# A change to a kernel

A Trainium2 kernel in raw Bass. Each change is traced through the code before it is run; then its result is given, and at the end why.

## The inputs

From the reference program:

~~~python
D_MODEL = 1024
BATCH = 1
SEQ = 256
DEPTH = 2
D_CONV = D_MODEL
CONV_GROUPS = 8
SHORT_CONV_K = 3
D_RNN = D_MODEL
RNN_HEADS = 4
RNN_HEAD_DIM = D_RNN // RNN_HEADS
RNN_CONV_K = 4
LRU_C = 8.0
N_BRANCH = 2
D_FF = 2816
D_IN = 3 * D_CONV + 2 * D_RNN + N_BRANCH * D_MODEL
SPLITS = (D_CONV, 2 * D_CONV, 3 * D_CONV, 3 * D_CONV + D_RNN, 3 * D_CONV + 2 * D_RNN)
ALPHA = (2.0 * DEPTH) ** 0.25
BETA = (8.0 * DEPTH) ** -0.25
LN_EPS = 1e-5
CTX_LEN = 256
GRID_W = 64
NORM_EPS = 1e-6
HY_WIDTH = 1024
HY_SHORT = 3
HY_EMB = 33
HY_BANDS = (HY_EMB - 1) // 2
HY_HIDDEN = 64
HY_TARGET = 1e-2
HY_SHORT_DECAY_PCT = 0.3
HY_LONG_DECAY_PCT = 1.5
ATT_HEADS = 8
ATT_KV_HEADS = 2
HEAD_DIM = 128
ATT_WIDTH = ATT_HEADS * HEAD_DIM
Q_BLOCK = 128
ROPE_THETA = 10000.0
EVEN_MIX = HY_WIDTH + ATT_WIDTH
EVEN_SPLITS = (3 * HY_WIDTH, HY_WIDTH, ATT_WIDTH, ATT_KV_HEADS * HEAD_DIM, ATT_KV_HEADS * HEAD_DIM, ATT_WIDTH)
EVEN_IN = sum(EVEN_SPLITS)
ML_HEADS = 8
ML_QK = 128
ML_V = 256
def setup_inputs(seed=0):
    out = dict(first_inputs(seed))
    for name, value in second_inputs(seed + 1).items():
        if name != "x":
            out[name + "_2"] = value
    return out
def setup_inputs(seed=0):
    import zlib
    import numpy as np
    out = dict(_drawn_inputs(seed))
    spreads = {}
    factors = {'b_merge': 4.488,
     'rc_b': 3.362,
     'rg_b': 8.0,
     'g_pre_2': 3.146,
     'g_post_2': 3.855,
     'e_conv_b_2': 5.447,
     'e_filt_freq_2': 8.0,
     'e_q_norm_2': 8.0,
     'e_k_norm_2': 8.0,
     'o_conv_b_2': 60.568,
     'o_head_norm_2': 23.979}
    for name, (base, spread) in spreads.items():
        noise = np.random.default_rng([zlib.crc32(name.encode()), seed]).standard_normal(out[name].shape)
        drawn = base * np.exp(spread * noise) if base else spread * noise
        out[name] = jnp.asarray(drawn.astype(out[name].dtype))
    for name, factor in factors.items():
        out[name] = (out[name] * factor).astype(out[name].dtype)
    return out
~~~

## The kernel

This version passes the check below. Parts that the changes do not touch are left out, as marked.

~~~python
from contextlib import ExitStack
import concourse.bass as bass
import numpy as np
from concourse import mybir
F32 = mybir.dt.float32
I32 = mybir.dt.int32
F32R = mybir.dt.float32r
ACT = mybir.ActivationFunctionType
ALU = mybir.AluOpType
P = 128
D = 1024
KT = D // P
SEQ = 256
RT = SEQ // P
DEPTH = 2
D_FF = 2816
FT = D_FF // P
FJ = FT // 2
HEADS = 4
LRU_C = 8.0
ALPHA = (2.0 * DEPTH) ** 0.25
LN_EPS = 1e-5
BLK = KT * 512
HALF = BLK // 2
RING = 3
HI = 3
W2_UNITS = 2 * FT
W2_BLOCKS = -(-W2_UNITS // KT)
UP_HALVES = 2 * FJ
DOWN_HALVES = W2_UNITS // 4
assert W2_UNITS % 4 == 0
LCOL = {}
# ... lines 33 to 37 left out
LCOLS = _at
TWO_PI = 2.0 * np.pi
MAGIC = 1.5 * 2.0 ** 23
PI_BELOW = 3.1415925
TWO_PI_PARTS = (6.28125, 0.0019350051879882812, float(np.float32(TWO_PI - 6.28125 - 0.0019350051879882812)))
ROWS = 2 * SEQ
GRID_W = 64
NORM_EPS = 1e-6
HY_EMB, HY_HIDDEN = 33, 64
HY_TARGET, HY_SHORT_DECAY, HY_LONG_DECAY = 1e-2, 0.3, 1.5
Q_HEADS, KV_HEADS, HD = 8, 2, 128
ROPE_THETA = 10000.0
ML_HEADS, ML_V = 8, 256
HYC = 13
MLC = 10
MASKED = 1e30
# ... lines 54 to 60 left out
CR = {}
# ... lines 62 to 65 left out
CRCOLS = _at
HYW = 4 * 512 + 256
FILTCOLS = SEQ + 2 * HY_HIDDEN + 2 * D + 4
def layer_blocks():
    up = lambda f: [(("up", f, j), 2) for j in range(FJ)]
    down = lambda f: [(("down", f, q), 2 if 2 * q + 1 < DOWN_HALVES else 1) for q in range(W2_BLOCKS)]
    mix = []
    for h in range(HEADS):
        mix += [(("cv", h), 2), (("xb", h), 2)]
    mix += [(("yg", 2), 2), (("rg",), 2)]
    mix += [(("yg", q), 2) for q in (0, 1, 3, 4, 5)]
    mix += [((k, q), 2) for k in ("oc", "or", "wo") for q in range(2)]
    return up(0) + down(0) + mix + up(1) + down(1)
L_BLOCKS = len(layer_blocks())
def number_blocks():
    block, half, n, h = {}, {}, 0, 0
    for l in range(DEPTH):
        for key, halves in layer_blocks():
            block[(l,) + key] = n
            n += 1
            for side in range(halves):
                half[(l,) + key + (side,)] = h
                h += 1
    return block, half, h
BLOCK_OF, HALF_OF, HALVES = number_blocks()
def plan_layer(last):
    uses, count, pair = {}, [0] * 8, [0]
    def pair_use(*key):
        for side in range(2):
            bank = 2 * pair[0] + side
            uses[key + (side,)] = (bank, count[bank])
            count[bank] += 1
        pair[0] ^= 1
    def turn_use(n):
        for bank in range(4):
            uses["turn", n, bank] = (bank, count[bank])
            count[bank] += 1
    def row_use(n):
        for r in range(RT):
            uses["y", n, r] = (4 + 2 * r, count[4 + 2 * r])
            count[4 + 2 * r] += 1
# ... lines 107 to 130 left out
def in_turn(*keyed):
    uses, count = {}, [0] * 8
    for *key, bank in keyed:
        uses[tuple(key)] = (bank, count[bank])
        count[bank] += 1
    return uses
def plan_banks():
# ... lines 138 to 141 left out
    segments = {
# ... lines 143 to 145 left out
        "even": (1, in_turn(
            ("f1", 1), ("f2", 2), *[("f3", t, q, 4 * t + q) for t in range(2) for q in range(4)],
            *[("pre", k, k) for k in range(KT)], ("fn", 0),
            *[("sp", p, h, (2 * p + h) % 8) for p in range(5) for h in range(2)],
            *[("gg", w, h, 4 + 2 * w + h) for w in range(2) for h in range(2)],
        )),
# ... lines 152 to 166 left out
    for name, (times, uses) in segments.items():
        per = [sum(b == bank for bank, _ in uses.values()) for b in range(8)]
        table[name] = {key: (bank, count[bank] + n, per[bank]) for key, (bank, n) in uses.items()}
        count = [c + times * p for c, p in zip(count, per)]
    return table
def build(nc, weights, cols, lnrows, consts, cols2, hy_consts, filt, gate_w, ctx_rows, x, out):
    plan = plan_banks()
    n_blocks = weights.shape[0]
    with ExitStack() as ctx:
        def sb(name, shape, dt=F32):
            return ctx.enter_context(nc.sbuf_tensor(name, shape, dt))
        def sem(name):
            return ctx.enter_context(nc.semaphore(name))
        at = [ctx.enter_context(nc.sbuf_tensor("floor", [P, 8], F32)) and 16544]
        def place(name, shape, dt=F32, offset=None):
            if offset is None:
                offset = at[0]
                at[0] += -(-4 * int(np.prod(shape[1:])) // 32) * 32
            return nc.alloc_sbuf_tensor_at(name, shape, dt, offset=offset)
        ring_at = at[0]
        ring = place("ring", [P, RING, KT, 512])
        w_lo = place("w_lo", [P, RING, BLK], F32R, ring_at)
        xrow_at = at[0]
        xrow = place("xrow", [P, 4, D])
        at[0] += 4 * 2 * HALF
        w_hi = place("w_hi", [P, HI, HALF], F32R, xrow_at + 4 * RT * D)
        xt_at = at[0]
        xt = place("xt", [P, KT, 512])
# ... lines 195 to 226 left out
        def part(n, *dims):
            view = arena[:, top[0]:top[0] + n]
            top[0] += n
            if len(dims) == 2:
                view = view.rearrange("p (a b) -> p a b", a=dims[0])
            return view
# ... lines 233 to 285 left out
        hy_w1 = filt_sb[0:HY_EMB, SEQ:SEQ + HY_HIDDEN]
        hy_w2 = filt_sb[0:HY_HIDDEN, SEQ + HY_HIDDEN:SEQ + 2 * HY_HIDDEN]
        hy_w3 = filt_sb[0:HY_HIDDEN, SEQ + 2 * HY_HIDDEN:FILTCOLS - 4]
        hyf = filt_sb[:, FILTCOLS - 4:FILTCOLS]
        top[0] = 0
        mt2 = part(2 * KT * SEQ, 2 * KT, SEQ)
        diag2 = arena[:, 0:4 * P].rearrange("p (r n) -> p r n", r=4)
        gw = part(2 * KT * 64).rearrange("p (g k n) -> p g k n", g=2, k=KT)
        g_i, g_b, g_c, g_m, g_t, g_u = (part(ROWS) for _ in range(6))
        c_t = part(4 * 64, 4, 64)
        em_t = part(RT * 64, RT, 64)
        ml_c = part(MLC + 8 + 4)
        q_pad = part(SEQ + 2)
        k_pad = part(2 * (SEQ + 2), 2, SEQ + 2)
        q_ml = part(SEQ)
        k_ml = part(ROWS)
        v_ml = part(4 * (ML_V + 1), 4, ML_V + 1)
        dec = part(2 * 4 * SEQ).rearrange("p (d k t) -> p d k t", d=2, k=4)
        dmask = part(2 * SEQ, 2, SEQ)
        p_ml = part(2 * 4 * SEQ).rearrange("p (d k t) -> p d k t", d=2, k=4)
        o_ml = part(RT * ML_V, RT, ML_V)
        h_ml = part(RT * ML_V, RT, ML_V)
        z_ml = part(2 * SEQ, 2, SEQ)
        t_ml = part(ROWS)
        den = part(32)
        banks = ctx.enter_context(nc.psum_tensor("banks", [P, 8, 512], F32))
        yacc = banks[:, 4:8, :].rearrange("p (r h) n -> p r (h n)", r=RT)
        wt_in = [sem(f"wt_in{s}") for s in range(RING)]
        wt_begun = sem("wt_begun")
        full = [sem(f"full{b}") for b in range(8)]
        free = [sem(f"free{b}") for b in range(8)]
        x_in = sem("x_in")
        c_in = sem("c_in")
        ready = sem("ready")
        row_in = sem("row_in")
        norm_done = sem("norm_done")
        xrow_done = sem("xrow_done")
        xc_done = sem("xc_done")
        gate_done = sem("gate_done")
        m2_done = sem("m2_done")
        root_done = sem("root_done")
        hg_done = sem("hg_done")
        x_hi_done = sem("x_hi_done")
        x_split = sem("x_split")
        w_hi_done = sem("w_hi_done")
        w_lo_done = sem("w_lo_done")
        w_used = sem("w_used")
        m_done = sem("m_done")
        names = ("ctx_in", "hy_in", "gw_in", "cond_done", "diag_done", "ssq_done", "zz_done", "gain_done",
                 "sin_in", "sin_out", "f_done", "abs_in", "abs_out", "conv_done", "copied", "th_done", "hg_in",
                 "prod_done", "mix_done", "sq_done", "root2", "kn_done", "k_done", "qg_done", "rope_done", "row_ok",
                 "p_done", "pn_done", "post_ss", "post_done", "gates_done", "rows_done", "hc_done", "qk_conv", "qk_th",
                 "qk_done", "dm_done", "dec_done", "pml_done", "den_in", "ml_th", "ml_ss_in", "ml_ss", "hn_done",
                 "ut_done", "gate_exp", "gate_ab", "ct_in", "em_in", "t_done", "even_free")
        S2 = {name: sem(name) for name in names}
        sp_exp = sem("sp_exp")
        sp_abs = sem("sp_abs")
        out_done = sem("out_done")
        block = ctx.enter_context(nc.Block())
        def uses_before(i, key):
            if key[0] == "layer":
                bank, n, _ = plan["layer", i][key[1:]]
                return bank, n
            bank, n, per = plan[key[0]][key[1:]]
            return bank, (i * per + n if per else n)
        def take(pe, i, *key):
            bank, n = uses_before(i, key)
            pe.wait_ge(free[bank], n + 1)
            return bank
        def filled(eng, i, *key):
            bank, n = uses_before(i, key)
            eng.wait_ge(full[bank], n + 1)
            return bank
        def released(eng, i, *key):
            bank, n = uses_before(i, key)
            eng.wait_ge(free[bank], n + 2)
        half_keys = {h: key for key, h in HALF_OF.items()}
        row_halves = [h for h, key in half_keys.items() if key[1] in ("down", "wo")]
        def ends_rows(key):
            kind, (q, side) = key[1], key[-2:]
            return (kind == "down" and 2 * q + side == DOWN_HALVES - 1) or (kind == "wo" and q == 1 and side == 1)
        row_counts = {}
        for h in row_halves:
            row_counts[h] = len(row_counts) + 1 - sum(ends_rows(half_keys[g]) for g in row_counts)
        def half_views(h):
            key = half_keys[h]
            slot, side = BLOCK_OF[key[:-1]] % RING, key[-1]
            if key[1] in ("down", "wo"):
                return (ring[:, slot, 4 * side:4 * side + 4, :],
                        w_hi[:, h % HI].rearrange("p (k n) -> p k n", k=4),
                        w_lo[:, slot, side * HALF:(side + 1) * HALF].rearrange("p (k n) -> p k n", k=4))
            if key[1] == "rg":
                return (ring[:, slot].rearrange("p k n -> p (k n)")[:, side * HALF:(side + 1) * HALF],
                        w_hi[:, h % HI], w_lo[:, slot, side * HALF:(side + 1) * HALF])
            return (ring[:, slot, :, side * SEQ:(side + 1) * SEQ],
                    w_hi[:, h % HI].rearrange("p (k n) -> p k n", k=KT),
                    w_lo[:, slot].rearrange("p (k n) -> p k n", k=KT)[:, :, side * SEQ:(side + 1) * SEQ])
        def half_used(eng, h):
            l, kind, *rest, side = half_keys[h]
            if ends_rows(half_keys[h]):
                n = 1 if kind == "wo" else 2 * rest[0]
                filled(eng, l, "layer", "y", n, RT - 1)
            elif kind in ("down", "wo"):
                eng.wait_ge(w_used, row_counts[h])
            elif kind == "rg":
                filled(eng, l, "layer", "rg", HEADS - 1, side)
            else:
                filled(eng, l, "layer", kind, *rest, side)
        block_ends = {}
        for h, key in half_keys.items():
            block_ends[BLOCK_OF[key[:-1]]] = h
        def block_used(eng, n):
            if n in block_ends:
                half_used(eng, block_ends[n])
            else:
                eng.wait_ge(wt_begun, n - DEPTH * L_BLOCKS + 2)
        @block.sync
        def _(sp):
            sp.dma_start(xrow[:, 0:RT, :], x.rearrange("o (r p) d -> p (o r) d", p=P)).then_inc(x_in, 16)
            sp.dma_start(cr[:], consts).then_inc(c_in, 16)
            sp.dma_start(c2[:], cols2).then_inc(c_in, 16)
            sp.dma_start(colsb[:], cols).then_inc(c_in, 16)
            for n in range(n_blocks):
                if n >= RING:
                    block_used(sp, n - RING)
                sp.dma_start(ring[:, n % RING], weights[n].rearrange("p (k n) -> p k n", k=KT)).then_inc(
                    wt_in[n % RING], 16)
            sp.wait_ge(S2["post_done"], 8 + 4)
            sp.dma_start(out.rearrange("o (r p) d -> p (o r) d", p=P), xrow[:, 0:RT, :]).then_inc(out_done, 16)
            sp.wait_ge(out_done, 16)
        @block.gpsimd
        def _(pool):
            nc.gpsimd.memset(cv_pad[:], 0.0).then_inc(ready, 1)
            nc.gpsimd.memset(xr_pad[:], 0.0).then_inc(ready, 1)
            for s in free:
                pool.sem_inc(s, 1)
            pool.wait_ge(x_in, 16)
            pool.sem_inc(xrow_done, 1)
            for l in range(DEPTH):
                for n in range(3):
                    for i in range(2):
                        pool.dma_start(bcast[:, i, :], lnrows[l * 6 + 2 * n + i:l * 6 + 2 * n + i + 1, :]
                                       .to_broadcast([P, D])).then_inc(row_in, 16)
                    pool.wait_ge(row_in, l * 96 + 32 * n + 32)
                    for r in range(RT):
                        pool.wait_ge(norm_done, l * 6 + RT * n + r + 1)
                        nc.gpsimd.tensor_tensor(xrow[:, r, :], z[:, r, :], bcast[:, 0, :], ALU.mult)
                        nc.gpsimd.drain()
                        nc.gpsimd.tensor_tensor(xrow[:, r, :], xrow[:, r, :], bcast[:, 1, :],
                                                ALU.add).then_inc(xrow_done, 1)
                    nc.gpsimd.drain()
            pool.wait_ge(norm_done, 6 * DEPTH)
            pool.dma_start(hyw[:], hy_consts[:, 0:HYW]).then_inc(S2["hy_in"], 16)
            pool.dma_start(window[:].rearrange("p a b -> p (a b)"), hy_consts[:, HYW:HYW + 2 * D])\
                .then_inc(S2["hy_in"], 16)
            pool.dma_start(filt_sb[0:HY_HIDDEN, :], filt).then_inc(S2["hy_in"], 16)
            half_used(pool, max(h for h in range(HALVES) if h % HI == 0))
            pool.dma_start(xrow[:, RT:2 * RT, :], ctx_rows.rearrange("o (r p) d -> p (o r) d", p=P)).then_inc(
                S2["ctx_in"], 16)
            pool.wait_ge(S2["post_done"], 8)
            pool.dma_start(gw[:].rearrange("p g k n -> p (g k n)"), gate_w).then_inc(S2["gw_in"], 16)
        @block.tensor
        def _(pe):
            def begun(first, mm):
                if first:
                    mm.then_inc(wt_begun, 1)
            def hi_ready(h):
                pe.wait_ge(w_hi_done, h + 1)
            def lo_ready(h):
                pe.wait_ge(w_lo_done, h + 1)
# ... lines 456 to 472 left out
            def pair(l, x_h, x_l, *key):
                for side in range(2):
                    columns_half(l, x_h, x_l, *key, side)
            def gates(l):
                his, los = zip(*(half_views(HALF_OF[l, "rg", side])[1:] for side in range(2)))
                for h in range(HEADS):
                    pe.wait_ge(xc_done, l * HEADS + h + 1)
                    for gate in range(2):
                        b = take(pe, l, "layer", "rg", h, gate)
                        if h == 0:
                            hi_ready(HALF_OF[l, "rg", gate])
                            lo_ready(HALF_OF[l, "rg", gate])
                        for j in range(2):
                            out = banks[:, b, j * SEQ:(j + 1) * SEQ]
# ... lines 487 to 493 left out
            def turn(l, n):
                for r in range(RT):
                    pe.wait_ge(norm_done, l * 6 + RT * n + r + 1)
                    for b in range(4):
                        if r == 0:
                            take(pe, l, "layer", "turn", n, b)
                        for k in (2 * b, 2 * b + 1):
                            mm = nc.tensor.transpose(
                                banks[:, b, (k % 2) * SEQ + r * P:(k % 2) * SEQ + (r + 1) * P],
                                z[:, r, k * P:(k + 1) * P], ident)
                        if r == RT - 1:
                            mm.then_inc(full[b], 1)
            def rows_half(l, src_hi, src_lo, kind, *key, depth, ready):
# ... lines 507 to 509 left out
                _, hi, lo = half_views(h)
                n = 1 if kind == "wo" else 2 * key[0]
                for low, parts in ((False, ((src_hi, hi), (src_lo, hi))), (True, ((src_hi, lo),))):
                    (lo_ready if low else hi_ready)(h)
                    for r in range(RT):
                        for u in range(4):
                            half, k = (u0 + u) // depth, (u0 + u) % depth
                            if half == 0 and r == 0 and not low:
                                ready(k)
                            for p, (g, w) in enumerate(parts):
                                mm = nc.tensor.matmul(yacc[:, r, half * 512:(half + 1) * 512],
                                                      g[:, k, r * P:(r + 1) * P], w[:, u, :],
                                                      start=k == 0 and p == 0 and not low,
                                                      stop=k == depth - 1 and low)
                        if low and u0 + 4 == 2 * depth:
                            mm.then_inc(full[4 + 2 * r], 1)
                if u0 + 4 < 2 * depth:
                    mm.then_inc(w_used, 1)
            def take_rows(l, n):
                for r in range(RT):
                    take(pe, l, "layer", "y", n, r)
            def ffn(l, f):
                pe.wait_ge(x_split, l * 3 + (0, 2)[f] + 1)
                for j in range(FJ):
                    pair(l, x_hi, x_lo, "up", f, j)
                take_rows(l, 2 * f)
                def product_ready(k):
                    if k % 2 == 0:
                        released(pe, l, "layer", "up", f, k // 2, 1)
                for q in range(DOWN_HALVES):
                    rows_half(l, gt_hi, gt_lo, "down", f, q // 2, q % 2, depth=FT, ready=product_ready)
            pe.wait_ge(c_in, 48)
            pe.wait_ge(x_in, 16)
            for b in range(4):
                pe.wait_ge(free[b], 1)
            for r in range(RT):
                for k in range(KT):
                    mm = nc.tensor.transpose(banks[:, k // 2, (k % 2) * SEQ + r * P:(k % 2) * SEQ + (r + 1) * P],
                                             xrow[:, r, k * P:(k + 1) * P], ident)
                    if r == RT - 1 and k % 2:
                        mm.then_inc(full[k // 2], 1)
            for l in range(DEPTH):
# ... lines 552 to 554 left out
                for h in range(HEADS):
                    pair(l, x_hi, x_lo, "cv", h)
                    pair(l, x_hi, x_lo, "xb", h)
                pair(l, x_hi, x_lo, "yg", 2)
                gates(l)
                for q in (0, 1, 3, 4, 5):
                    pair(l, x_hi, x_lo, "yg", q)
                pe.wait_ge(S2["ut_done"], l * HEADS + HEADS)
                for q in range(2):
                    pair(l, ut_hi, ut_lo, "oc", q)
                pe.wait_ge(hg_done, l + 1)
                for q in range(2):
                    pair(l, hg_hi, hg_lo, "or", q)
                take_rows(l, 1)
                def merged_ready(k):
                    if k % 2 == 0:
                        pe.wait_ge(m_done, l * 4 + k // 2 + 1)
                for q in range(4):
                    rows_half(l, mt_hi, mt_lo, "wo", q // 2, q % 2, depth=KT, ready=merged_ready)
                turn(l, 1)
                ffn(l, 1)
                if l < DEPTH - 1:
                    turn(l, 2)
            at = [DEPTH * L_BLOCKS]
            def arrived():
                n = at[0]
                at[0] += 1
                pe.wait_ge(wt_in[n % RING], 16 * (n // RING + 1))
                return n % RING
            def group(out, pairs, done=None, first=False):
                for n, (lhs, rhs) in enumerate(pairs):
                    mm = nc.tensor.matmul(out, lhs, rhs, start=n == 0, stop=n == len(pairs) - 1)
                    begun(first and n == 0, mm)
                if done is not None:
                    mm.then_inc(full[done], 1)
                return mm
            def tile_t(s, t, cols_n=ROWS):
                return [(ring[:, s, k, t * P:(t + 1) * P], xt[:, k, 0:cols_n]) for k in range(KT)]
            def tile_r(s, c0, c1, r):
                return [(xt[:, k, r * P:(r + 1) * P], ring[:, s, k, c0:c1]) for k in range(KT)]
            def turn_all(seg, src, layer):
                pe.wait_ge(S2["zz_done"], 4 * layer + 4)
                for k in range(KT):
                    take(pe, 0, seg, "pre", k)
                    for r in range(4):
                        mm = nc.tensor.matmul(banks[:, k, r * P:(r + 1) * P], xrow[:, r, k * P:(k + 1) * P],
                                              src[:, r, :], start=True, stop=True)
                    mm.then_inc(full[k], 1)
            pe.wait_ge(S2["cond_done"], 1)
            def modulation(i):
                b = take(pe, i, "mod", "mod")
                def turn_rows(u):
                    released(pe, i, "mod", "row", u)
                    for t in range(4 * u, 4 * u + 4):
                        mm = group(banks[:, b, 2 * t:2 * t + 2], [(mod_rows[:, t * P:(t + 1) * P], ident[0:2, 0:2])])
                    return mm
                for u in range(4):
                    s = arrived()
                    row = take(pe, i, "mod", "row", u)
                    group(banks[0:2, row, :], [(cond[:, k, :], ring[:, s, k, :]) for k in range(KT)], done=row,
                          first=True)
                    if u:
# ... lines 617 to 639 left out
            for p, (table, k0, src) in enumerate(((dft_c, 0, f_sum), (dft_n, 0, f_sum), (dft_c, 1, f_sum),
                                                  (dft_s, 0, f_dif), (dft_s, 1, f_dif))):
                for h in range(2):
                    b = take(pe, 0, "even", "sp", p, h)
                    group(banks[:, b, :], [(table[:, t, k0 * P:(k0 + 1) * P], src[:, t, h * 512:(h + 1) * 512])
                                           for t in range(2)], done=b)
# ... lines 646 to 652 left out
            def long_conv(i):
                pe.wait_ge(S2["prod_done"], i + 1)
                b = take(pe, i, "hyena", "hc")
                for w in range(2):
                    mm = group(banks[:, b, w * SEQ:(w + 1) * SEQ],
                               [(prod[:, p // 2, p % 2, w, :], idft[:, p, :]) for p in range(4)])
                mm.then_inc(full[b], 1)
            for i in range(KT):
                s = arrived()
                for t, key in enumerate((("x", 0), ("x", 1), ("x", 2), ("g",))):
                    b = take(pe, i, "hyena", *key)
                    group(banks[:, b, :], tile_t(s, t), done=b, first=t == 0)
                    if t == 0 and i:
                        long_conv(i - 1)
                pe.wait_ge(S2["hg_in"], i + 1)
# ... lines 668 to 698 left out
            def project(i, s, t, half=None):
                key = (("q", 0), ("q", 1), ("g", 0), ("g", 1))[t]
                b = take(pe, i, "heads", *key) if not half else plan["heads"][key][0]
                c0, c1 = (0, ROWS) if half is None else (half * SEQ, (half + 1) * SEQ)
                group(banks[:, b, c0:c1], [(ring[:, s, k, t * P:(t + 1) * P], xt[:, k, c0:c1]) for k in range(KT)],
                      done=b if half != 0 else None, first=t == 0 and not half)
            s = arrived()
            project(0, s, 0)
            for i in range(Q_HEADS // 2):
                for a in range(2):
# ... lines 709 to 719 left out
                    if a == 0:
                        project(i, s, 1)
                    else:
                        project(i, s, 3, 1)
                        if more:
                            s = arrived()
                    pe.wait_ge(S2["rope_done"], 2 * i + a + 1)
                    for r in range(4):
                        keys = k_t[:, kv, 0:ROWS] if r < RT else k_t[:, kv, SEQ:ROWS]
                        b = take(pe, i, "heads", "s", a, r)
                        group(banks[:, b, 0:keys.shape[-1]], [(q_sb[:, a, r * P:(r + 1) * P], keys)], done=b)
                        if r % 2:
                            if a == 0 and r == 1:
                                project(i, s, 2)
                            elif a == 0:
                                project(i, s, 3, 0)
                            elif more:
                                project(i + 1, s, 0, r // 2)
                            pe.wait_ge(S2["pn_done"], 8 * i + 4 * a + r + 1)
                            for j in ((0, 1) if r == 1 else (2,)):
                                b = take(pe, i, "heads", "pt", a, j)
                                for kt in range(2):
                                    for rr in range(2):
                                        src = p_sb[:, rr, (2 * j + kt) * P:(2 * j + kt + 1) * P] if j < 2 else \
                                            p_sb[:, rr, kt * P:(kt + 1) * P]
                                        c0 = kt * SEQ + rr * P
# ... lines 746 to 756 left out
            def out_rows(seg, src, tiles, key):
                for h in range(2):
                    bs = [take(pe, 0, seg, "y", *key(h, r)) for r in range(tiles)]
                    for half_k in range(2):
                        s = arrived()
                        for r in range(tiles):
                            for k in range(KT):
                                kk = KT * half_k + k
                                mm = nc.tensor.matmul(banks[:, bs[r], :], src[:, kk, r * P:(r + 1) * P], ring[:, s, k, :],
                                                      start=kk == 0, stop=kk == 2 * KT - 1)
                                begun(r == 0 and k == 0, mm)
                            if half_k:
                                mm.then_inc(full[bs[r]], 1)
# ... lines 770 to 781 left out
            def queries_keys(i):
                s = arrived()
                b = take(pe, i, "ml", "q")
                group(banks[:, b, 0:SEQ], tile_t(s, 0, SEQ), done=b, first=True)
                b = take(pe, i, "ml", "k")
                group(banks[:, b, :], tile_t(s, 1), done=b)
                return s
            def values(i, s):
                for t in range(2):
                    b = take(pe, i, "ml", "v", t)
                    for r in (2 * t, 2 * t + 1):
                        mm = group(banks[:, b, (r % 2) * 256:(r % 2 + 1) * 256], tile_r(s, 256, 512, r))
                    mm.then_inc(full[b], 1)
# ... lines 795 to 805 left out
            for i in range(ML_HEADS):
# ... lines 807 to 831 left out
                for d in range(2):
                    pe.wait_ge(S2["pml_done"], 4 * i + 2 * d + 2)
                    for r in range(RT):
                        b = take(pe, i, "ml", "n", d, r)
                        own = [2 + j for j in range(2) if (j <= r if d == 0 else j >= r)]
                        group(banks[:, b, 0:ML_V + 1],
                              [(p_ml[:, d, kt, r * P:(r + 1) * P], v_ml[:, (kt + 2) % 4, :]) for kt in [0, 1] + own],
# ... lines 839 to 846 left out
                                                 h_ml[:, r, t * P:(t + 1) * P], ident)
                mm.then_inc(full[b], 1)
            pe.wait_ge(S2["t_done"], 2 * ML_HEADS)
            out_rows("odd_y", mt2, RT, lambda h, r: (r, h))
        @block.scalar
        def _(act):
            def turned(l, n):
                lc = colsb[:, l * LCOLS:(l + 1) * LCOLS]
                for b in (0, 2):
                    filled(act, l, "layer", "turn", n, b)
                    for k in (2 * b, 2 * b + 1):
                        g0 = LCOL["ln_g"] + 8 * n + k
                        b0 = LCOL["ln_b"] + 8 * n + k
                        last = nc.scalar.activation(xs[:, k, :], banks[:, b, (k % 2) * SEQ:(k % 2 + 1) * SEQ],
                                                    ACT.Identity, scale=lc[:, g0:g0 + 1],
                                                    bias=lc[:, b0:b0 + 1])
                    last.then_inc(free[b], 1)
                    features_hi(b)
            def features_hi(b):
                nc.scalar.drain()
                nc.scalar.activation(x_hi[:, 2 * b:2 * b + 2, :], xs[:, 2 * b:2 * b + 2, :], ACT.Copy)\
                    .then_inc(x_hi_done, 1)
            def weights_hi(h):
                if h >= HALVES:
                    return
                key = half_keys[h]
                n = BLOCK_OF[key[:-1]]
                if key[-1] == 0:
                    act.wait_ge(wt_in[n % RING], 16 * (n // RING + 1))
                if h >= HI:
                    half_used(act, h - HI)
                raw, hi, _ = half_views(h)
                nc.scalar.activation(hi, raw, ACT.Copy).then_inc(w_hi_done, 1)
            def after(l, *key):
                weights_hi(HALF_OF[(l,) + key] + HI)
            def ffn(l, f):
                for j in range(FJ):
                    after(l, "up", f, j, 0)
                    b = filled(act, l, "layer", "up", f, j, 0)
                    if j >= 2:
                        released(act, l, "layer", "up", f, j - 2, 1)
                    nc.scalar.activation(sg[:, j % 2, :], banks[:, b, :], ACT.Silu).then_inc(free[b], 1)
                    after(l, "up", f, j, 1)
                for q in range(DOWN_HALVES):
                    after(l, "down", f, q // 2, q % 2)
            for b in (0, 2):
                act.wait_ge(full[b], 1)
                for k in (2 * b, 2 * b + 1):
                    last = nc.scalar.activation(xs[:, k, :], banks[:, b, (k % 2) * SEQ:(k % 2 + 1) * SEQ],
                                                ACT.Copy)
                last.then_inc(free[b], 1)
                features_hi(b)
            for h in range(HI):
                weights_hi(h)
            act.wait_ge(sp_abs, 1)
            nc.scalar.activation(small[:, 16:32], small[:, 0:16], ACT.Exp).then_inc(sp_exp, 1)
            for l in range(DEPTH):
# ... lines 904 to 921 left out
                def merge_gate(q, side):
                    b = filled(act, l, "layer", "yg", q, side)
                    k = 4 * (q % 2) + 2 * side
                    for j in range(2):
                        kk = 8 * (q // 2 - 1) + k + j
                        last = nc.scalar.activation(th_g[:, kk, :], banks[:, b, j * SEQ:(j + 1) * SEQ],
                                                    ACT.Tanh, scale=0.5, bias=half_m[:, kk:kk + 1])
                    last.then_inc(free[b], 1)
# ... lines 930 to 932 left out
                for h in range(HEADS):
                    for gate, th in ((0, th_i), (1, th_r)):
                        if h == HEADS - 1:
                            after(l, "rg", gate)
                        b = filled(act, l, "layer", "rg", h, gate)
                        for j in range(2):
                            k = 2 * h + j
# ... lines 940 to 963 left out
                for q in (3, 4, 5):
                    for side in range(2):
                        after(l, "yg", q, side)
                        merge_gate(q, side)
                for kind in ("oc", "or", "wo"):
                    for q in range(2):
                        for side in range(2):
# ... lines 971 to 975 left out
            A = nc.scalar
            def copy(dst, src, then=None, func=ACT.Copy, **kw):
                x = A.activation(dst, src, func, **kw)
                if then is not None:
                    x.then_inc(then, 1)
            act.wait_ge(c_in, 48)
# ... lines 982 to 987 left out
            def modulation(i):
                for u in range(4):
                    b = filled(act, i, "mod", "row", u)
                    copy(mod_rows[:, u * 512:(u + 1) * 512], banks[0:2, b, :], free[b])
            def sine(n):
                act.wait_ge(S2["sin_in"], n + 1)
                copy(z512[0:HY_HIDDEN, n, 0:SEQ], z512[0:HY_HIDDEN, n, SEQ:512], S2["sin_out"], ACT.Sin)
# ... lines 995 to 1000 left out
            def pre(seg, layer):
                for k in range(0, KT, 2):
                    b = filled(act, 0, seg, "pre", k)
                    for w in range(2):
                        x = A.activation(xt[:, k, w * SEQ:(w + 1) * SEQ], banks[:, b, w * SEQ:(w + 1) * SEQ],
                                         ACT.Identity, scale=gain[:, layer, k, w:w + 1], bias=mod[:, layer, k, w:w + 1])
                    x.then_inc(free[b], 1)
# ... lines 1008 to 1011 left out
            for p in range(5):
                for h in range(2):
                    b = filled(act, 0, "even", "sp", p, h)
                    copy(spec[:, p, h * 512:(h + 1) * 512], banks[:, b, :], free[b])
            for w in range(2):
# ... lines 1017 to 1065 left out
            def post(seg, tiles, key, layer):
                for r in range(tiles):
                    for h in range(2):
                        b = filled(act, 0, seg, "y", *key(h, r))
                        copy(q_j, banks[:, b, :], S2["post_ss"], ACT.Square, accum_out=rs[:, 16 + 2 * r + h:17 + 2 * r + h])
                        A.drain()
# ... lines 1072 to 1132 left out
        def _(dve):
            v = nc.vector
            def turned(l, n):
                lc = colsb[:, l * LCOLS:(l + 1) * LCOLS]
                for b in (1, 3):
                    filled(dve, l, "layer", "turn", n, b)
                    for k in (2 * b, 2 * b + 1):
                        g0 = LCOL["ln_g"] + 8 * n + k
                        b0 = LCOL["ln_b"] + 8 * n + k
                        last = v.tensor_scalar(xs[:, k, :], banks[:, b, (k % 2) * SEQ:(k % 2 + 1) * SEQ],
                                               lc[:, g0:g0 + 1], lc[:, b0:b0 + 1], ALU.mult,
                                               ALU.add)
                    last.then_inc(free[b], 1)
                features_split(l * 3 + n + 1)
            def features_lo(b):
                return v.tensor_tensor(x_lo[:, 2 * b:2 * b + 2, :], xs[:, 2 * b:2 * b + 2, :],
                                       x_hi[:, 2 * b:2 * b + 2, :].bitcast(F32), ALU.subtract)
            def features_split(n):
                v.drain()
                for b in (1, 3):
                    v.tensor_copy(x_hi[:, 2 * b:2 * b + 2, :], xs[:, 2 * b:2 * b + 2, :])
                v.drain()
                for b in (1, 3):
                    features_lo(b)
                for j, b in enumerate((0, 2)):
                    dve.wait_ge(x_hi_done, 2 * n + j + 1)
                    last = features_lo(b)
                last.then_inc(x_split, 1)
            def weights_lo(h):
                if h >= HALVES:
                    return
                dve.wait_ge(w_hi_done, h + 1)
                raw, hi, lo = half_views(h)
                v.tensor_tensor(lo, raw, hi.bitcast(F32), ALU.subtract).then_inc(w_lo_done, 1)
            def after(l, *key):
                weights_lo(HALF_OF[(l,) + key] + HI)
            def rsqrt(dst, var, tmp):
                v.tensor_scalar(dst.bitcast(I32), var.bitcast(I32), -0.5, float(0x5F3759DF), ALU.mult, ALU.add)
                for _ in range(3):
                    v.drain()
                    v.tensor_tensor(tmp, dst, dst, ALU.mult)
                    v.drain()
                    v.tensor_tensor(tmp, tmp, var, ALU.mult)
                    v.drain()
                    v.tensor_scalar(tmp, tmp, -0.5, 1.5, ALU.mult, ALU.add)
                    v.drain()
                    v.tensor_tensor(dst, dst, tmp, ALU.mult)
                v.drain()
# ... lines 1181 to 1212 left out
            def split(dst_hi, dst_lo, src):
                v.drain()
                v.tensor_copy(dst_hi, src)
                v.drain()
                return v.tensor_tensor(dst_lo, src, dst_hi.bitcast(F32), ALU.subtract)
# ... lines 1218 to 1247 left out
            def both(n):
                return small[:, 16 * n:16 * n + 16].rearrange("p (l k) -> p l k", l=DEPTH)
            v.scalar_tensor_tensor(both(0), ap, -1.0, ap, ALU.mult, ALU.min).then_inc(sp_abs, 1)
            v.tensor_scalar(half_bs[:], lcs[:, :, LCOL["rg_b"]:LCOL["rg_b"] + 16], 0.5, None, ALU.mult)
            v.tensor_scalar(half_ms[:], lcs[:, :, LCOL["b_merge"]:LCOL["b_merge"] + 16], 0.5, None, ALU.mult)
# ... lines 1253 to 1265 left out
                def taps(name, k, n):
                    return [lc[:, LCOL[name] + 8 * i + k:LCOL[name] + 8 * i + k + 1] for i in range(n)]
# ... lines 1268 to 1373 left out
            def flat(t):
                return t.rearrange("p a b -> p (a b)")
            def prenorm(layer, dst):
                dve.wait_ge(S2["ssq_done"], 4 * layer + 4)
                v.tensor_scalar(rs[:, 24:28], rs[:, 0:4], 1.0 / D, NORM_EPS, ALU.mult, ALU.add)
                v.drain()
                rsqrt(rs[:, 28:32], rs[:, 24:28], rs[:, 40:44])
                for r in range(4):
                    v.tensor_scalar(dst[:, r, :], ident, rs[:, 28 + r:29 + r], None, ALU.mult)\
                        .then_inc(S2["zz_done"], 1)
            def modulation(i):
                b = filled(dve, i, "mod", "mod")
                v.tensor_tensor(flat(mod[:].rearrange("p l t w -> p (l t) w"))[:, i * 32:i * 32 + 32],
                                banks[:, b, 0:32], c2[:, i * 32 + C2["b_mod"]:i * 32 + C2["b_mod"] + 32], ALU.add)\
                    .then_inc(free[b], 1)
            def sine_angle(n, key):
# ... lines 1390 to 1400 left out
                v.drain()
                v.tensor_scalar(u, u, PI_BELOW, -PI_BELOW, ALU.min, ALU.max).then_inc(S2["sin_in"], 1)
            prenorm(0, diag)
            dve.wait_ge(xrow_done, 1 + 6 * DEPTH)
# ... lines 1405 to 1425 left out
            def pre(seg, layer):
                for k in range(1, KT, 2):
                    b = filled(dve, 0, seg, "pre", k)
                    for w in range(2):
                        x = v.tensor_scalar(xt[:, k, w * SEQ:(w + 1) * SEQ], banks[:, b, w * SEQ:(w + 1) * SEQ],
                                            gain[:, layer, k, w:w + 1], mod[:, layer, k, w:w + 1], ALU.mult, ALU.add)
                    x.then_inc(free[b], 1)
# ... lines 1433 to 1512 left out
            def rope(dst, src, b, tmp):
                v.tensor_tensor(tmp[:, 0, :], src, cos, ALU.mult)
                v.tensor_tensor(tmp[:, 1, :], sin, banks[:, b, 0:SEQ], ALU.mult)
                v.drain()
                return v.tensor_tensor(dst, tmp[:, 0, :], tmp[:, 1, :], ALU.add)
# ... lines 1518 to 1609 left out
            G = slice(0, 64)
# ... lines 1611 to 1724 left out
    def block(m):
        k, n = m.shape
        assert (k, n) == (D, 512), (k, n)
        return m.reshape(KT, P, n).transpose(1, 0, 2).reshape(P, BLK)
    def units(m):
        k = m.shape[0] // P
        u = [m[j * P:(j + 1) * P, h * 512:(h + 1) * 512] for h in range(2) for j in range(k)]
        u += [np.zeros_like(u[0])] * (-len(u) % KT)
        return [np.stack(u[j:j + KT], 1).reshape(P, BLK) for j in range(0, len(u), KT)]
    out = []
    for l in range(DEPTH):
        def ffn(f):
            w1 = i["ffn_w1"][l, f]
            for j in range(FJ):
                c = 256 * j
                out.append(block(np.concatenate([w1[:, c:c + 256], w1[:, D_FF + c:D_FF + c + 256]], 1)))
            out.extend(units(i["ffn_w2"][l, f]))
# ... lines 1742 to 1759 left out
    def block(*parts):
        m = np.concatenate(parts, 1)
        k, n = m.shape
        return m.reshape(KT, P, n).transpose(1, 0, 2).reshape(P, BLK)
    def tall(m):
        u = [m[j * P:(j + 1) * P, h * 512:(h + 1) * 512] for h in range(2) for j in range(2 * KT)]
        return [np.stack(u[j:j + KT], 1).reshape(P, BLK) for j in range(0, len(u), KT)]
# ... lines 1767 to 1782 left out
    def col(v):
        return np.asarray(v).reshape(-1, P).T
    parts = [np.stack([col(i["c_2"][0]), col(i["c_ctx_2"])], 2).reshape(P, 16)]
    for name in ("b_mod_2", "g_pre_2", "g_post_2"):
        parts.append(np.repeat(np.concatenate([col(i[name][l]) for l in range(2)], 1), 2, 1))
# ... lines 1788 to 1790 left out
    parts.append(np.stack([v for c in hy for v in c], 1))
# ... lines 1792 to 1805 left out
def gate_weights(i):
    w = np.zeros((D, 2, 64), np.float32)
    for g in range(4):
        c0 = 32 * (g // 2)
        w[:, g % 2, c0:c0 + ML_HEADS] = i["o_w_in_2"][0][:, 8 * D + ML_HEADS * g:8 * D + ML_HEADS * (g + 1)]
    return np.ascontiguousarray(w.reshape(KT, P, 2, 64).transpose(1, 2, 0, 3).reshape(P, -1))
# ... lines 1812 to 1825 left out
def resident_constants():
# ... lines 1827 to 1837 left out
    rows_, cols_ = (pos // GRID_W).astype(f32), (pos % GRID_W).astype(f32)
    ang = np.concatenate([np.tile(inv[:, None] * p_[None, :], (2, 1)) for p_ in (rows_, cols_)], 0).astype(f32)
# ... lines 1840 to 1852 left out
    def tiles(m):
        return m.reshape(-1, P, m.shape[1]).transpose(1, 0, 2).reshape(P, -1)
# ... lines 1855 to 1861 left out
def columns(i):
    def col(m):
        return m.reshape(-1, P).T
    return np.concatenate([col(np.asarray(i[name][l]).reshape(-1)) for l in range(DEPTH) for name in LCOL], 1)
def kernel(**inputs):
# ... lines 1867 to 1882 left out
    args = {n: nc.dram_tensor(n, a.shape, mybir.dt.from_np(a.dtype), kind="ExternalInput").ap()
            for n, a in arrays.items()}
    out = nc.dram_tensor("out", (1, SEQ, D), F32, kind="ExternalOutput").ap()
# ... lines 1886 to 1889 left out
~~~

## The check

Each version is built for the chip and then run in the instruction-level simulator with its race detector on. The run must end, and the outputs must be finite and agree with the reference within bounds. A version can fail by a data race, a semaphore race, a deadlock, NaN or inf, wrong values, a read of memory that it has not written, or a refusal by the build. The simulator fills memory that was never written with NaN and refuses most reads of bytes that still belong to an earlier tile.

## Change 1, to the kernel above

~~~diff
--- before.py
+++ after.py
@@ -310,7 +310,7 @@
         den = part(32)
         banks = ctx.enter_context(nc.psum_tensor("banks", [P, 8, 512], F32))
         yacc = banks[:, 4:8, :].rearrange("p (r h) n -> p r (h n)", r=RT)
-        wt_in = [sem(f"wt_in{s}") for s in range(RING)]
+        wt_in = [[sem(f"wt_in{s}_{side}") for side in range(2)] for s in range(RING)]
         wt_begun = sem("wt_begun")
         full = [sem(f"full{b}") for b in range(8)]
         free = [sem(f"free{b}") for b in range(8)]
@@ -391,14 +391,24 @@
                 filled(eng, l, "layer", "rg", HEADS - 1, side)
             else:
                 filled(eng, l, "layer", kind, *rest, side)
-        block_ends = {}
+        block_halves = {}
         for h, key in half_keys.items():
-            block_ends[BLOCK_OF[key[:-1]]] = h
-        def block_used(eng, n):
-            if n in block_ends:
-                half_used(eng, block_ends[n])
-            else:
+            block_halves.setdefault(BLOCK_OF[key[:-1]], []).append(h)
+        def side_used(eng, n, side):
+            if n in block_halves:
+                half_used(eng, block_halves[n][min(side, len(block_halves[n]) - 1)])
+            elif side == 0:
                 eng.wait_ge(wt_begun, n - DEPTH * L_BLOCKS + 2)
+        def block_side(n, side):
+            key = half_keys[block_halves[n][0]] if n in block_halves else None
+            if key is not None and key[1] in ("down", "wo"):
+                return (ring[:, n % RING, 4 * side:4 * side + 4, :],
+                        weights[n][:, side * HALF:(side + 1) * HALF].rearrange("p (k n) -> p k n", k=4))
+            if key is not None and key[1] == "rg":
+                return (ring[:, n % RING].rearrange("p k n -> p (k n)")[:, side * HALF:(side + 1) * HALF],
+                        weights[n][:, side * HALF:(side + 1) * HALF])
+            cols_ = slice(side * SEQ, (side + 1) * SEQ)
+            return ring[:, n % RING, :, cols_], weights[n].rearrange("p (k n) -> p k n", k=KT)[:, :, cols_]
         @block.sync
         def _(sp):
             sp.dma_start(xrow[:, 0:RT, :], x.rearrange("o (r p) d -> p (o r) d", p=P)).then_inc(x_in, 16)
@@ -406,10 +416,10 @@
             sp.dma_start(c2[:], cols2).then_inc(c_in, 16)
             sp.dma_start(colsb[:], cols).then_inc(c_in, 16)
             for n in range(n_blocks):
-                if n >= RING:
-                    block_used(sp, n - RING)
-                sp.dma_start(ring[:, n % RING], weights[n].rearrange("p (k n) -> p k n", k=KT)).then_inc(
-                    wt_in[n % RING], 16)
+                for side in range(2):
+                    if n >= RING:
+                        side_used(sp, n - RING, side)
+                    sp.dma_start(*block_side(n, side)).then_inc(wt_in[n % RING][side], 16)
             sp.wait_ge(S2["post_done"], 8 + 4)
             sp.dma_start(out.rearrange("o (r p) d -> p (o r) d", p=P), xrow[:, 0:RT, :]).then_inc(out_done, 16)
             sp.wait_ge(out_done, 16)
@@ -579,7 +589,8 @@
             def arrived():
                 n = at[0]
                 at[0] += 1
-                pe.wait_ge(wt_in[n % RING], 16 * (n // RING + 1))
+                for side in range(2):
+                    pe.wait_ge(wt_in[n % RING][side], 16 * (n // RING + 1))
                 return n % RING
             def group(out, pairs, done=None, first=False):
                 for n, (lhs, rhs) in enumerate(pairs):
@@ -871,8 +882,7 @@
                     return
                 key = half_keys[h]
                 n = BLOCK_OF[key[:-1]]
-                if key[-1] == 0:
-                    act.wait_ge(wt_in[n % RING], 16 * (n // RING + 1))
+                act.wait_ge(wt_in[n % RING][key[-1]], 16 * (n // RING + 1))
                 if h >= HI:
                     half_used(act, h - HI)
                 raw, hi, _ = half_views(h)
~~~

### Trace

1. The diff in order.
- `wt_in` becomes a 3 by 2 list of semaphores, three more than before.
- `block_ends` becomes `block_halves`, and `block_used` becomes `side_used(eng, n, side)`, which waits on one half of the old block.
- `block_side(n, side)` is new. It gives the ring region and DRAM region of one side: k 0:4 or 4:8 for "down" and "wo", a flat half for "rg", and columns 0:256 or 256:512 of all eight k otherwise.
- The `sp` loop issues two DMAs per block, each behind its own wait, incrementing `wt_in[n % RING][side]`.
- `arrived()` waits on both sides.
- `weights_hi` waits on the semaphore of its own side for every half.

2. Semaphore supply. `wt_in` has 6 entries, `full` and `free` 16, `names` about 50, and the single ones about 25. That is near 100, below the 256 per core that the Trainium skill's overview page gives. No SBUF is added.

3. Shapes of the new DMAs. For "down" and "wo" the destination is `[128, 4, 512]`, and the source is 2048 columns rearranged to `[128, 4, 512]`. For "rg" both are `[128, 2048]`. Otherwise both are `[128, 8, 256]`, with a contiguous last dimension of 256 fp32. Partitions come from dim 0 in each. The two sides together cover all 4096 elements of a slot. These operands are in order.

4. First trips. n = 0, 1, 2 issue six DMAs with no wait. `weights_hi(0)` waits for `wt_in[0][0]` at 16 and `weights_hi(1)` for `wt_in[0][1]` at 16. Each half reads exactly the columns that its own DMA wrote, since `half_views` uses `side * SEQ:(side + 1) * SEQ`, as `block_side` does. One DMA's 16 is the full count, so the data has landed.

5. n = 3, slot 0, old block 0. Both are "up" blocks. Side 0 waits through `half_used` on `filled(..., "up", 0, 0, 0)`, the completed bank of that side. `w_lo` is placed at `ring_at`, so the ring bytes hold the low parts until the matmuls have used them. A completed bank needs those low products. The body of `columns_half` is partly left out, but the old code already took `full` as the sign that a half was used. New side 0 writes columns 0:256, exactly what old side 0 used. Side 1 waits for old side 1. Trips n = 3 to 10 have this form.

6. Can `wt_in` be met by a wrong increment there? Block 3 side 0 is issued after block 0 side 0 was used, which follows ACT's wait at 16. The next wait is 32, so the counts stay separate.

7. What happens when the layout changes? `layer_blocks` starts with `up(0)`: FJ = 22 // 2 = 11, so blocks 0 to 10 are "up". `W2_UNITS` is 44 and `W2_BLOCKS` is 6, so blocks 11 to 16 are "down". At n = 11 the slot is 11 % 3 = 2 and the old block is 8, `("up", 0, 8)`, whose sides are columns 0:256 and 256:512 of all k.

8. For n = 11, side 0, `side_used(sp, 8, 0)` picks `block_halves[8][0]` and waits only for the full bank of up j = 8 side 0. `block_side(11, 0)` then has key[1] == "down" and returns `ring[:, 2, 0:4, :]`, all 512 columns of k 0 to 3. Columns 256:512 of k 0 to 3 belong to side 1 of block 8. Per partition that is 4 * 256 * 4 = 4096 bytes of live data.

9. Who still reads those bytes? `pair` runs `for side in range(2): columns_half(...)`, so the side 0 bank completes before PE works on side 1. Side 1 reads its low weights from `w_lo[:, 2]` viewed as k by n, columns 256:512, which are the same ring bytes.

10. Could an earlier `sp` wait cover this? The preceding waits are those of n = 10: up j = 7 side 0 and side 1. Neither follows the use of up j = 8 side 1. The wait for that side, `side_used(sp, 8, 1)`, comes after the side 0 DMA was issued. The `wt_in` waits on ACT govern reading new data, not the old readers. Nothing orders the DMA write of block 11 side 0 after PE's reads of block 8 side 1. The old loop waited on `block_ends`, the last half, before writing any byte; that protection is gone.

11. Is this only nominal? The DMA may start as soon as the side 0 bank is full, which is when PE turns to side 1 of the same block. The window is open in every run, at n = 11, 12 and 13 (old blocks 8, 9 and 10).

12. Other changes of layout. From "down" to "cv" the new side 0 covers columns 0:256 of all k, while old side 0 covers only k 0:4, so k 4:8 of the other half may be live; for example n = 17 over block 14. "rg" uses a flat half, equal to the k 0:4 span, and meets column neighbours with the same mismatch. "wo" into the second part of the kernel repeats it.

13. Block 16 has one half (`DOWN_HALVES` = 11). Its side 1 DMA has no reader waiting for it. At n = 19, `side_used(sp, 16, 1)` falls back by `min` to half 0, whose use does not show that this separate DMA landed. The DMA page of the Trainium skill says that two DMAs on one queue are not ordered in their writes, so this is a second possible conflict, later than n = 11.

14. Second part and deadlock. For blocks without halves, side 1 skips its wait, but `sp` has already passed the `wt_begun` wait of side 0, which covers the whole old block. `arrived()` waits for both sides. The new waits are never later than the old ones on `sp`, so no cycle appears.

15. Ranking. The earliest fault is the DMA of block 11 side 0 into slot 2 against PE's low-weight reads for up j = 8 side 1, unordered on every schedule. Wrong values could follow, but the unordered access itself comes first. The forecast is a data race.

Verdict before the run: it fails with a data race (chance of passing: 3 in 100).

### Result

The version failed with a data race.

~~~text
RaceCondition: Single-core race (core 0)
WRITE(ring_49) without proper synchronization with prior op READ(w_lo_50) which is PE instruction #849, but this WRITE is only synchronized with PE instructions through #832. The current op is SDMA packets on HWDGE queue of SP (qSPDynamicHW) engines 0,1,2,3,4,5,6,7,8,9,10,11,12,13,14,15 (#26 on engine 0).
Prior Instruction I-1686 :  PE Matmult wait:S[w_lo_done]>=18 out=[dt.float32@banks_set+512:[[4096, 128], [1, 256]]] in=[dt.float32r@x_hi_55_set:[[2048, 128], [1, 256]], dt.float32r@w_lo_50_set+8448:[[12288, 128], [1, 128]]] start_tensor_calc=False stop_tensor_calc=False tile_size=(128, 128) tile_position=(0, 0) 
Current Instruction I-133 :  SP DMACopy wait:S[full0]>=6 out=[dt.float32@ring_49_set+8192:[[12288, 128], [1, 2048]]] in=[dt.float32@weights_set+5767168:[[4096, 128], [1, 2048]]] queue=qSPDynamicHW mode=Copy oob_is_err=True cce_op=AluOpType.bypass single_packet=False ant_dge_precooked=True  update:S[wt_in2_0]+=16
~~~

## Trying a fix

Steps 8 to 10 found this fault. The write to `ring_49` at +8192 is block 11 side 0 in slot 2, held only by `full0>=6`; the `w_lo_50` read at +8448, behind `w_lo_done>=18`, is block 8 side 1. Steps 12 and 13 name other places for the repair: further changes of layout, and the unread second DMA of block 16.

~~~diff
--- before.py
+++ after.py
@@ -395,7 +395,13 @@
         for h, key in half_keys.items():
             block_halves.setdefault(BLOCK_OF[key[:-1]], []).append(h)
+        def by_rows(n):
+            return n in block_halves and half_keys[block_halves[n][0]][1] in ("down", "wo", "rg")
         def side_used(eng, n, side):
             if n in block_halves:
-                half_used(eng, block_halves[n][min(side, len(block_halves[n]) - 1)])
+                halves = block_halves[n]
+                if side == 0 and len(halves) == 1:
+                    eng.wait_ge(wt_in[n % RING][1], 16 * (n // RING + 1))
+                same = by_rows(n) == by_rows(n + RING)
+                half_used(eng, halves[min(side, len(halves) - 1) if same else -1])
             elif side == 0:
                 eng.wait_ge(wt_begun, n - DEPTH * L_BLOCKS + 2)
~~~

With equal layouts each side still waits only for its own old half, over the same bytes. With different layouts side 0 waits for the last old half, as the passing kernel did. The landing wait at n = 19 asks `wt_in[1][1]` for 96, which six issued DMAs supply, so it cannot deadlock. No semaphore or memory is added. The remaining risk is a left-out use of `wt_in` or a half whose completion sign covers less than assumed. Chance of passing: 90 in 100.

The patched version passed the check.

The run confirms the patch as a whole; no run tested the landing wait alone, and the patched version was not run on a chip. It cures the fault: a side that spans both old halves now waits for the last one. Given up is the early start of side 0 at changes of layout. The landing wait also serves blocks 54, 71 and 109, and their unread side 1 DMAs are still issued.

## Why change 1 failed

The deciding rule comes from the code: `w_lo` is placed at `ring_at`, so the bytes of a slot stay live until the low weights of every half in them have been read. The kernel before the change waited on `block_ends`, the last half, before writing any byte. A chip could be harmed too, since the semaphore wait is the only ordering between SP's DMA and PE's later reads. How often the values break there is not run.

The trace in hindsight. The forecast was right, by the real cause. Steps 7 to 10 decided it; the message also settles step 9's order, which leaned on the partly left-out `columns_half`.

One step is false. Step 12: ""wo" into the second part of the kernel repeats it". A layer ends `up(1) + down(1)`, so "wo" is followed by up(1), and "down" blocks precede the second part.

The other changes of layout in step 12 and the unread DMA in step 13 were never run as separate faults. At n = 19 side 0 already writes columns 0:256 of k 4:8, bytes of block 16's unread DMA, so that conflict begins one DMA before the one step 13 names. In the patched version changes of layout wait for the last old half, and side 0 waits for the unread DMA to land.

To carry over. When one transfer into a ring slot is split into halves with a wait each, check at every change of layout between the old and new block that the awaited use is ordered after the uses of every old half whose bytes the new half overwrites. Check also blocks that have only one half with a reader: the transfer of the unread half must have landed before its bytes are written again.
